# A change to a kernel

A Trainium2 kernel in Tile for eight cores. Each change is traced through the code before it is run; then its result is given, and at the end why.

## The inputs

From the reference program:

~~~python
D_MODEL = 1024
BATCH = 1
SEQ = 512
DEPTH = 1
SB_HEADS = 8
SB_HEAD_DIM = 64
SB_BLOCK = 128
DN_HEADS = 4
DN_KEY_DIM = 128
DN_VALUE_DIM = 128
DN_CONV = 4
DN_CHUNK = 64
D_FF = 2816
N_MOD = 9
EPS = 1e-6
SB_W = SB_HEADS * SB_HEAD_DIM
DN_QK_W = DN_HEADS * DN_KEY_DIM
DN_V_W = DN_HEADS * DN_VALUE_DIM
IN_SPLITS = (SB_W, SB_W, SB_W, DN_QK_W, DN_QK_W, DN_V_W, DN_V_W, DN_HEADS, DN_HEADS, D_MODEL, D_MODEL)
IN_WIDTH = 3 * SB_W + 2 * DN_QK_W + 2 * DN_V_W + 2 * DN_HEADS + 2 * D_MODEL
kernel_name = "hybrid_stickbreak_gdn_macaron_adaln"
_drawn_inputs = setup_float32
def setup_float32(seed: int = 0) -> dict:
    key = jax.random.key(0)
    ks = jax.random.split(key, 24)
    nrm = lambda k, shape, fan_in: jax.random.normal(k, shape, jnp.float32) * (fan_in ** -0.5)
    gain = lambda k, shape: 1.0 + 0.02 * jax.random.normal(k, shape, jnp.float32)
    dt = jnp.exp(jax.random.uniform(ks[14], (DEPTH, DN_HEADS), jnp.float32, np.log(1e-3), np.log(1e-1)))
    return {
        "x": jax.random.normal(ks[0], (BATCH, SEQ, D_MODEL), jnp.float32),
        "c": jax.random.normal(ks[1], (BATCH, D_MODEL), jnp.float32),
        "w_ada": nrm(ks[2], (DEPTH, D_MODEL, N_MOD * D_MODEL), D_MODEL),
        "b_ada": 0.02 * jax.random.normal(ks[3], (DEPTH, N_MOD * D_MODEL), jnp.float32),
        "g_ffn1": gain(ks[4], (DEPTH, D_MODEL)),
        "w_ffn1_in": nrm(ks[5], (DEPTH, D_MODEL, 2 * D_FF), D_MODEL),
        "w_ffn1_out": nrm(ks[6], (DEPTH, D_FF, D_MODEL), D_FF),
        "g_mix": gain(ks[7], (DEPTH, D_MODEL)),
        "w_in": nrm(ks[8], (DEPTH, D_MODEL, IN_WIDTH), D_MODEL),
        "g_q_sb": gain(ks[9], (DEPTH, SB_HEAD_DIM)),
        "g_k_sb": gain(ks[10], (DEPTH, SB_HEAD_DIM)),
        "w_conv": nrm(ks[11], (DEPTH, DN_CONV, 2 * DN_QK_W + DN_V_W), DN_CONV),
        "a_log": jnp.log(jax.random.uniform(ks[12], (DEPTH, DN_HEADS), jnp.float32, 1.0, 16.0)),
        "dt_bias": dt + jnp.log(-jnp.expm1(-dt)),
        "g_dn_out": gain(ks[13], (DEPTH, DN_VALUE_DIM)),
        "w_up_sb": nrm(ks[15], (DEPTH, SB_W, D_MODEL), SB_W),
        "w_up_dn": nrm(ks[16], (DEPTH, DN_V_W, D_MODEL), DN_V_W),
        "w_out": nrm(ks[17], (DEPTH, D_MODEL, D_MODEL), D_MODEL),
        "g_ffn2": gain(ks[18], (DEPTH, D_MODEL)),
        "w_ffn2_in": nrm(ks[19], (DEPTH, D_MODEL, 2 * D_FF), D_MODEL),
        "w_ffn2_out": nrm(ks[20], (DEPTH, D_FF, D_MODEL), D_FF),
    }
def setup_float32(seed=0):
    import zlib
    import numpy as np
    out = dict(_drawn_inputs(seed))
    spreads = {}
    factors = {'g_ffn1': 6.603,
     'g_mix': 5.443,
     'g_q_sb': 32.003,
     'g_k_sb': 32.314,
     'g_dn_out': 24.198,
     'g_ffn2': 21.437}
    for name, (base, spread) in spreads.items():
        noise = np.random.default_rng([zlib.crc32(name.encode()), seed]).standard_normal(out[name].shape)
        drawn = base * np.exp(spread * noise) if base else spread * noise
        out[name] = __import__('jax').numpy.asarray(drawn.astype(out[name].dtype))
    for name, factor in factors.items():
        out[name] = (out[name] * factor).astype(out[name].dtype)
    return out
def setup_inputs():
    return {k: jnp.asarray(v).astype(jnp.bfloat16) for k, v in setup_float32(0).items()}
~~~

## The kernel

This version passes the check below.

~~~python
import numpy as np
import ml_dtypes
import concourse.bass as bass
import concourse.tile as tile
from concourse import mybir
bf = mybir.dt.bfloat16
f32 = mybir.dt.float32
AF = mybir.ActivationFunctionType
ALU = mybir.AluOpType
ACT_E = mybir.EngineType.Activation
SP_E = mybir.EngineType.SP
G8 = [list(range(8))]
EPS = 1e-6
FK = [(0, 128), (128, 128), (256, 96)]
def input_shard_spec():
    ax = ("core_a", "core_b", "hbm")
    return {
        "w_ffn1_out": (None, ax, None),
        "w_ffn2_out": (None, ax, None),
        "w_ada": (None, ax, None),
        "c": (None, ax),
    }
BANKS = dict(
    pma=[0], pmb=[4], tp=[1, 2, 3, 4], rp=[5], pB=[6], rp2=[4], hp=[4], pab=[0, 5, 6, 1], pa=[2], pb=[3],
    po=[0, 5, 6, 1, 2, 3, 0, 5], pr=[6, 1], pq=[4], pf=[4, 2], wps=[5], wpt=[1],
    pba=[1], pk0=[0], pk1=[4], pk2=[5], pqk=[7], pvz=[6], pgb=[2], pgc=[1], pc=[3], pss=[1], pkk=[4],
    pD0=[1], pD1=[4], pP=[2], ptk=[0], pkq=[5], ptv=[3], pqn=[6], pks=[0], prr=[5], pvt=[3],
    zp=[7, 6, 0], lp=[6, 7, 0], pY=[2, 1], pM=[4], pE=[2], pS=[1], pO=[3], pf_=[4], pys=[2],
    pus=[6], pud=[4], pw=[7])
def _consts():
    i = np.arange(128)
    ident = np.eye(128)
    incl = (i[:, None] <= i[None, :]) * 1.0
    ut = (i[:, None] > i[None, :]) * 1.0
    blk = ((i[:, None] // 64) == (i[None, :] // 64)) * 1.0
    sel = np.zeros((128, 128))
    sel[64 + np.arange(64), np.arange(64)] = 1.0
    nmask = np.where(i[:, None] < i[None, :], 0.0, -1e30)
    lv = []
    for b in (1, 2, 4, 8, 16, 32, 64):
        jb, ib = i[:, None] // b, i[None, :] // b
        lv.append(-1.0 * ((jb % 2 == 0) & (ib == jb + 1)))
    arr = np.concatenate([ident, incl, ut, blk, sel, nmask] + lv + [ident] * 4 + [-ident], axis=1)
    return arr.astype(ml_dtypes.bfloat16), incl.astype(np.float32)
def kernel(tc, ins, outs):
    nc = tc.nc
    V, S, P, T = nc.vector, nc.scalar, nc.gpsimd, nc.tensor
    out = outs[0]
    cb_np, cf_np = _consts()
    cb_d = nc.inline_tensor(cb_np, name="cst_b")
    cf_d = nc.inline_tensor(cf_np, name="cst_f")
    with tc.sbuf_pool(name="sb", bufs=1) as pool, tc.psum_pool(name="ps", bufs=1) as pp, \
            tc.manual_schedule(engines={ACT_E, SP_E, mybir.EngineType.PE, mybir.EngineType.DVE}):
        def st(shape, dt, name, tag=None):
            return pool.tile(shape, dt, name=name, tag=tag or name)
        uses = {}
        def ps(shape, dt, name):
            seq = BANKS[name]
            uses[name] = uses.get(name, -1) + 1
            return pp.tile(shape, dt, name=name, tag="b%d" % seq[uses[name] % len(seq)])
        def mm(o, l, r, a, z, skip=False):
            T.matmul(o, lhsT=l, rhs=r, start=a, stop=z, skip_group_check=skip)
        def keep_warm(rhs, n, name="wps"):
            wps = ps([128, 512], f32, name)
            for _ in range(n):
                mm(wps[:, 0:rhs.shape[1]], rhs[:, 0:128], rhs, True, True)
        def after(load, trig):
            tc.add_manual_dep(load.ins, trig.ins.name,
                              mybir.DependencyInfo(mybir.DependencyClass.Sync, mybir.DependencyReason.DATA),
                              reason="load yields the DMA queues to the exchange")
        D = nc.sync.dma_start
        S.preload_act_table_set("natural_log_exp_and_others")
        ccol = st([128, 1], bf, "ccol")
        D(out=ccol[:], in_=ins["c"].rearrange("o p -> p o"))
        wa = st([128, 9216], bf, "wa", "t_wa")
        D(out=wa[:, 0:2048], in_=ins["w_ada"][0][:, 0:2048])
        cb = st([128, cb_np.shape[1]], bf, "cb")
        ident = cb[:, 0:128]
        m_incl, m_ut, m_blk, m_sel, m_neg = (cb[:, 128 * k:128 * k + 128] for k in range(1, 6))
        lvm = [cb[:, 768 + 128 * k:896 + 128 * k] for k in range(7)]
        ident4 = cb[:, 768 + 896:768 + 896 + 512]
        nident = cb[:, 2176:2304]
        xt = st([128, 4, 1024], bf, "xt", "t_xt")
        xsrc = ins["x"][0].rearrange("(b p) d -> p b d", p=128)
        S.dma_start(out=cb[:, 0:128], in_=cb_d[:, 0:128])
        D(out=xt[:, 0], in_=xsrc[:, 0])
        S.dma_start(out=xt[:, 1], in_=xsrc[:, 1])
        D(out=xt[:, 2], in_=xsrc[:, 2])
        S.dma_start(out=xt[:, 3], in_=xsrc[:, 3])
        rows = st([96, 128], bf, "rows")
        rows2 = st([14, 128], bf, "rows2")
        for k, n in enumerate(("g_ffn1", "g_mix", "g_ffn2")):
            D(out=rows[8 * k:8 * k + 8], in_=ins[n][0].rearrange("(k p) -> k p", p=128))
        D(out=rows[24:96], in_=ins["b_ada"][0].rearrange("(k p) -> k p", p=128))
        pid = nc.sync.partition_id()
        h = pid // 2
        par = pid % 2
        oth = (1 - par) * 64
        w1 = st([128, 8, 2, 352], bf, "w1", "t_w")
        w1s = ins["w_ffn1_in"][0].rearrange("(k p) n -> p k n", p=128)
        w1o = st([128, 3, 1024], bf, "w1o", "t_wo")
        nhalf = st([128, 4], f32, "nhalf")
        phalf = st([128, 4], f32, "phalf")
        ones = st([128, 128], bf, "ones")
        onesf = st([128, 128], f32, "onesf")
        epst = st([128, 1], f32, "epst")
        one1 = st([128, 1], f32, "one1")
        epf = st([128, 1], f32, "epf")
        V.memset(ones[:], 1.0)
        V.memset(epst[:], EPS)
        V.memset(one1[:], 1.0)
        V.memset(onesf[:], 1.0)
        P.memset(phalf[:], 0.5)
        P.memset(epf[:], 16.0 * 128.0 * EPS * EPS)
        zeros = st([128, 512], bf, "zeros")
        P.memset(zeros[:], 0.0)
        cs = st([128, 4], f32, "cs")
        chl = st([128, 2], bf, "chl")
        S.activation(cs[:, 0:1], ccol[:], AF.Exp, scale=-1.0)
        V.tensor_scalar(cs[:, 1:2], cs[:, 0:1], 1.0, None, op0=ALU.add)
        V.reciprocal(cs[:, 2:3], cs[:, 1:2])
        V.tensor_tensor(cs[:, 3:4], cs[:, 2:3], ccol[:], op=ALU.mult)
        V.tensor_copy(chl[:, 0:1], cs[:, 3:4])
        V.tensor_tensor(chl[:, 1:2], cs[:, 3:4], chl[:, 0:1], op=ALU.subtract)
        def ada(b0, b1, name):
            nb = b1 - b0
            pm = ps([128, nb, 2], f32, "pm" + name)
            for b in range(nb):
                mm(pm[:, b], wa[:, 128 * (b0 + b):128 * (b0 + b) + 128], chl[:], True, True)
            mine = st([128, nb], f32, "mm" + name)
            V.tensor_reduce(mine[:], pm[:], axis=mybir.AxisListType.X, op=ALU.add)
            every = st([128, 8, nb], f32, "me" + name)
            with tc.collective(replica_groups=G8, shared_outs=[every[:]], sems=1) as cc:
                inc = cc.remote_dma_broadcast_einops(every[:], mine[:], remote_sem=cc.sems[0],
                                                     repeat="R p f -> S p R f")
                cc.wait_inc(cc.sems[0], inc, acquire=[every[:]])
                trig = cc.last_trigger
            return every, trig
        def ada_sum(every, nb, name):
            red = st([128, nb], f32, "mr" + name)
            V.tensor_reduce(red[:], every[:].rearrange("p r b -> p b r"), axis=mybir.AxisListType.X, op=ALU.add)
            return red
        ev0, trig_a = ada(0, 16, "a")
        for q in range(4):
            for ab in (0, 1):
                dl = D(out=w1[:, 2 * q:2 * q + 2, ab],
                       in_=w1s[:, 2 * q:2 * q + 2, bass.ds(pid * 352 + 2816 * ab, 352)])
                if q == 0 and ab == 0:
                    after(dl, trig_a)
        D(out=wa[:, 2048:9216], in_=ins["w_ada"][0][:, 2048:9216])
        D(out=cb[:, 128:], in_=cb_d[:, 128:])
        cvs = ins["w_conv"][0]
        D(out=rows2[0:4], in_=cvs[:, bass.ds(h * 128 + 512, 128)])
        D(out=rows2[4:8], in_=cvs[:, bass.ds(h * 128, 128)])
        D(out=rows2[8:12, 0:64], in_=cvs[:, bass.ds(h * 128 + oth + 1024, 64)])
        D(out=rows2[8:12, 64:128], in_=cvs[:, bass.ds(pid * 64 + 1024, 64)])
        D(out=rows2[12:13, 0:64], in_=ins["g_q_sb"][:, :])
        D(out=rows2[12:13, 64:128], in_=ins["g_k_sb"][:, :])
        D(out=rows2[13:14, 0:64], in_=ins["g_dn_out"][0:1, bass.ds(oth, 64)])
        D(out=rows2[13:14, 64:128], in_=ins["g_dn_out"][0:1, bass.ds(par * 64, 64)])
        xo = st([64, 1024], bf, "xo")
        D(out=xo[:], in_=ins["x"][0][bass.ds(pid * 64, 64), :])
        D(out=w1o[:, 0:2], in_=ins["w_ffn1_out"][0][0:256].rearrange("(k p) n -> p k n", p=128))
        D(out=w1o[0:96, 2], in_=ins["w_ffn1_out"][0][256:352])
        cf = st([128, 128], f32, "cf")
        D(out=cf[:], in_=cf_d[:, :])
        al = st([128, 2], bf, "al")
        D(out=al[:, 0:1], in_=ins["a_log"][0:1, bass.ds(h, 1)].partition_broadcast(128))
        D(out=al[:, 1:2], in_=ins["dt_bias"][0:1, bass.ds(h, 1)].partition_broadcast(128))
        wsrc = ins["w_in"][0].rearrange("(k p) n -> p k n", p=128)
        wkq = st([128, 8, 3, 128], bf, "wkq")
        wvz = st([128, 8, 128], bf, "wvz")
        wba = st([128, 8, 2], bf, "wba")
        wqk = st([128, 8, 128], bf, "wqk")
        wr = st([128, 8, 2, 128], bf, "wr")
        D(out=wba[:, :, 0:1], in_=wsrc[:, :, bass.ds(h + 3584, 1)])
        D(out=wba[:, :, 1:2], in_=wsrc[:, :, bass.ds(h + 3588, 1)])
        D(out=wkq[:, :, 0], in_=wsrc[:, :, bass.ds(h * 128 + 2048, 128)])
        D(out=wkq[:, :, 1], in_=wsrc[:, :, bass.ds(h * 128 + 1536, 128)])
        D(out=wkq[:, :, 2, 0:64], in_=wsrc[:, :, bass.ds(h * 128 + oth + 2560, 64)])
        D(out=wkq[:, :, 2, 64:128], in_=wsrc[:, :, bass.ds(pid * 64 + 2560, 64)])
        D(out=wvz[:, :, 0:64], in_=wsrc[:, :, bass.ds(pid * 64 + 1024, 64)])
        D(out=wvz[:, :, 64:128], in_=wsrc[:, :, bass.ds(pid * 64 + 3072, 64)])
        D(out=wqk[:, :, 0:64], in_=wsrc[:, :, bass.ds(pid * 64, 64)])
        D(out=wqk[:, :, 64:128], in_=wsrc[:, :, bass.ds(pid * 64 + 512, 64)])
        ss = st([128, 8], f32, "ss")
        V.memset(ss[:], 0.0)
        junk = st([128, 2, 1024], bf, "junk", "t_part0")
        rx = st([128, 4], f32, "rx")
        rB = st([128, 512], f32, "rB")
        def sqv(b, o, n, col):
            V.scalar_tensor_tensor(junk[:, 1, o:o + n], xt[:, b, o:o + n], 1.0, xt[:, b, o:o + n],
                                   op0=ALU.mult, op1=ALU.mult, accum_out=ss[:, col:col + 1])
        def gains(red, b0, jsh, jsc, gofs, name):
            g = st([128, 8], f32, "g" + name)
            t = st([128, 16], f32, "gt_" + name)
            V.tensor_tensor(t[:, 0:8], red[:, 8 * jsc - b0:8 * jsc - b0 + 8], vecs[:, 24 + 8 * jsc:32 + 8 * jsc], op=ALU.add)
            V.scalar_tensor_tensor(g[:], t[:, 0:8], 1.0, vecs[:, gofs:gofs + 8], op0=ALU.add, op1=ALU.mult)
            V.tensor_tensor(t[:, 8:16], red[:, 8 * jsh - b0:8 * jsh - b0 + 8], vecs[:, 24 + 8 * jsh:32 + 8 * jsh], op=ALU.add)
            return g, t[:, 8:16]
        S.activation(junk[:, 0], xt[:, 0], AF.Square, accum_out=ss[:, 0:1])
        sqv(1, 0, 1024, 1)
        sqv(3, 0, 1024, 3)
        S.activation(junk[:, 0, 0:512], xt[:, 2, 0:512], AF.Square, accum_out=ss[:, 2:3])
        sqv(2, 512, 512, 4)
        V.tensor_tensor(ss[:, 2:3], ss[:, 2:3], ss[:, 4:5], op=ALU.add)
        rp = ps([128, 128], bf, "rp")
        tps = []
        for j in range(4):
            tp = ps([128, 2, 512], bf, "tp")
            tps.append(tp)
        for b in (1, 0, 3, 2):
            for k in range(8):
                T.transpose(tps[k // 2][:, k % 2, 128 * b:128 * b + 128], xt[:, b, 128 * k:128 * k + 128], ident)
            if b == 3:
                T.transpose(rp[:, 0:96], rows[0:96, :], ident[0:96, 0:96])
        vecs = st([128, 128], f32, "vecs")
        V.tensor_copy(vecs[:, 0:96], rp[:, 0:96])
        S.activation(rx[:], ss[:, 0:4], AF.Ln, scale=1.0 / 1024, bias=epst[:])
        S.activation(rx[:], rx[:], AF.Exp, scale=-0.5)
        rxh = st([128, 2, 4], bf, "rxh")
        V.tensor_copy(rxh[:, 0], rx[:])
        V.tensor_tensor(rxh[:, 1], rx[:], rxh[:, 0], op=ALU.subtract)
        dgx = st([128, 2, 4, 128], bf, "dgx", "t_ggb")
        for i in (0, 1):
            V.tensor_tensor(dgx[:, i], ident.unsqueeze(1).to_broadcast([128, 4, 128]),
                            rxh[:, i].unsqueeze(2).to_broadcast([128, 4, 128]), op=ALU.mult)
        r0 = ada_sum(ev0, 16, "a")
        g1, s1 = gains(r0, 0, 0, 1, 0, "1")
        keep_warm(xt[:, 2, 0:512], 2)
        pB = ps([128, 512], f32, "pB")
        for i in (0, 1):
            mm(pB[:], ones[:], dgx[:, i].rearrange("p b t -> p (b t)"), i == 0, i == 1)
        S.copy(rB[:, 0:256], pB[:, 0:256])
        V.tensor_copy(rB[:, 256:512], pB[:, 256:512])
        u1 = st([128, 8, 512], bf, "u1", "t_u1")
        u1f = st([128, 2, 512], f32, "u1f", "t_part1")
        for k in range(8):
            V.scalar_tensor_tensor(u1f[:, k % 2], tps[k // 2][:, k % 2], g1[:, k:k + 1], rB[:], op0=ALU.mult, op1=ALU.mult)
            S.activation(u1[:, k], u1f[:, k % 2], AF.Identity, bias=s1[:, k:k + 1])
        S.preload_act_table_set("silu_and_others")
        def ffn(uk, win, wout, name, mid=None, gate=None):
            hid = st([128, 3, 512], bf, "hid" + name, "t_hid")
            sil = st([128, 3, 512], f32, "sil" + name, "t_sil")
            def act(m, w, pa, pb):
                S.activation(sil[0:w, m], pa[0:w], AF.Silu)
                V.tensor_tensor(hid[0:w, m], sil[0:w, m], pb[0:w], op=ALU.mult)
            acc = [ps([128, 512], f32, "pab") for _ in range(4)]
            for k in range(8):
                for i in range(4):
                    mm(acc[i][:], win[:, k, i % 2, 128 * (i // 2):128 * (i // 2) + 128], uk(k), k == 0, k == 7)
            act(0, 128, acc[0], acc[1])
            act(1, 128, acc[2], acc[3])
            pa = ps([128, 512], f32, "pa")
            pb = ps([128, 512], f32, "pb")
            for k in range(8):
                mm(pa[0:96], win[:, k, 0, 256:352], uk(k), k == 0, k == 7)
            for k in range(8):
                mm(pb[0:96], win[:, k, 1, 256:352], uk(k), k == 0, k == 7)
            act(2, 96, pa, pb)
            S.preload_act_table_set("natural_log_exp_and_others")
            parts = [st([128, 8, 4, 64], bf, "part%d%s" % (i, name), "t_part%d" % i) for i in (0, 1)]
            recvs = [st([128, 8, 4, 64], bf, "recv%d%s" % (i, name), "t_recv%d" % i) for i in (0, 1)]
            for grp in ((0, 1, 2, 3), (4, 5, 6, 7)):
                i = grp[0] // 4
                pos = [ps([128, 512], f32, "po") for _ in grp]
                for n in grp:
                    for k in (0, 1):
                        mm(pos[n % 4][:], wout[:, k, 128 * n:128 * n + 128], hid[:, k], k == 0, False)
                for n in grp:
                    mm(pos[n % 4][:], wout[0:96, 2, 128 * n:128 * n + 128], hid[0:96, 2], False, True)
                    src = pos[n % 4][:].rearrange("p (s t) -> p s t", s=8)
                    if n % 2 and gate is not None:
                        V.tensor_scalar(parts[i][:, :, n % 4], src, gate[:, n:n + 1], None, op0=ALU.mult)
                    elif n % 2:
                        V.tensor_copy(parts[i][:, :, n % 4], src)
                    else:
                        S.activation(parts[i][:, :, n % 4], src, AF.Copy,
                                     scale=1.0 if gate is None else gate[:, n:n + 1])
                if i == 0 and mid is not None:
                    mid()
            trigs = []
            with tc.collective(replica_groups=G8, shared_outs=[r[:] for r in recvs], sems=2) as cc:
                for i in (0, 1):
                    inc = cc.remote_dma_broadcast_einops(
                        recvs[i][:].rearrange("p r n t -> p r (n t)"), parts[i][:].rearrange("p r n t -> p r (n t)"),
                        remote_sem=cc.sems[i], rearrange="R p S f -> S p R f")
                    cc.wait_inc(cc.sems[i], inc, acquire=[recvs[i][:]])
                    trigs.append(cc.last_trigger)
            return recvs, trigs
        def bcn(ap, n=4):
            return ap.unsqueeze(2).to_broadcast([128, n, 64])
        def rsum(i, recvs, gate, hprev, hn):
            pr = ps([128, 4, 64], f32, "pr")
            for r in range(8):
                mm(pr[:], ident, recvs[i][:, r], r == 0, r == 7)
            if gate is None:
                V.tensor_tensor(hn[:, 4 * i:4 * i + 4], pr[:], hprev[:, 4 * i:4 * i + 4], op=ALU.add)
                return
            t = st([128, 4, 64], f32, "rt" + hn.name, "t_rt%d" % i)
            V.tensor_tensor(t[:], pr[:], bcn(gate[:, 4 * i:4 * i + 4]), op=ALU.mult)
            V.tensor_tensor(hn[:, 4 * i:4 * i + 4], t[:], hprev[:, 4 * i:4 * i + 4], op=ALU.add)
        def norm_gather(hn, g, s, name, produce):
            sq = st([128, 8, 64], bf, "sq" + name, "t_sq")
            hg = st([128, 8, 64], f32, "hg" + name, "t_hg")
            pq = ps([128, 64], f32, "pq")
            for i in (0, 1):
                produce(i)
                sl = slice(4 * i, 4 * i + 4)
                S.activation(sq[:, sl], hn[:, sl], AF.Square)
                P.tensor_tensor(hg[:, sl], hn[:, sl], bcn(g[:, sl]), op=ALU.mult)
            for k in range(8):
                mm(pq[:], ones[:], sq[:, k], k == 0, k == 7)
            keep_warm(sq[:].rearrange("p n t -> p (n t)"), 7)
            rb = st([128, 64], f32, "rb" + name, "t_rb")
            S.activation(rb[:], pq[:], AF.Ln, scale=1.0 / 1024, bias=epst[:])
            S.activation(rb[:], rb[:], AF.Exp, scale=-0.5)
            un = [st([128, 4, 64], bf, "un%d%s" % (i, name), "t_un%d" % i) for i in (0, 1)]
            ug = [st([128, 8, 4, 64], bf, "ug%d%s" % (i, name), "t_ug%d" % i) for i in (0, 1)]
            for i in (0, 1):
                sl = slice(4 * i, 4 * i + 4)
                V.tensor_tensor(hg[:, sl], hg[:, sl], rb[:].unsqueeze(1).to_broadcast([128, 4, 64]), op=ALU.mult)
                V.tensor_tensor(un[i][:], hg[:, sl], bcn(s[:, sl]), op=ALU.add)
            keep_warm(un[1][:].rearrange("p n t -> p (n t)"), 8)
            trig = None
            with tc.collective(replica_groups=G8, shared_outs=[ug[0][:], ug[1][:]], sems=2) as cc:
                for i in (0, 1):
                    inc = cc.remote_dma_broadcast_einops(
                        ug[i][:].rearrange("p r n t -> p r (n t)"), un[i][:].rearrange("p n t -> p (n t)"),
                        remote_sem=cc.sems[i], repeat="R p f -> S p R f")
                    cc.wait_inc(cc.sems[i], inc, acquire=[ug[i][:]])
                    trig = cc.last_trigger
            return (lambda k: ug[k // 4][:, :, k % 4]), ug, trig
        h0 = st([128, 8, 64], f32, "h0")
        md = {}
        def mid1():
            md["ev"] = ada(16, 72, "b")[0]
            rp2 = ps([128, 128], bf, "rp2")
            T.transpose(rp2[:, 0:14], rows2[0:14, :], ident[0:14, 0:14])
            V.tensor_copy(vecs[:, 96:110], rp2[:, 0:14])
            hp = ps([128, 8, 64], bf, "hp")
            for k in range(8):
                T.transpose(hp[:, k], xo[:, 128 * k:128 * k + 128], ident[0:64, 0:64])
            V.tensor_copy(h0[:], hp[:])
        rc1, trg1 = ffn(lambda k: u1[:, k], w1, w1o, "1", mid=mid1)
        r1 = ada_sum(md["ev"], 56, "b")
        for nm, j, sc in (("gt1", 2, 0.5), ("gt2", 5, 0.5), ("gt3", 8, 0.5)):
            g = st([128, 8], f32, nm)
            V.tensor_tensor(g[:], r1[:, 8 * j - 16:8 * j - 8], vecs[:, 24 + 8 * j:32 + 8 * j], op=ALU.add)
            V.tensor_scalar(g[:], g[:], sc, None, op0=ALU.mult)
            md[nm] = g
        md["2"] = gains(r1, 16, 3, 4, 8, "2")
        md["3"] = gains(r1, 16, 6, 7, 16, "3")
        gt1, gt2, gt3 = md["gt1"], md["gt2"], md["gt3"]
        dg = st([128, 12, 128], bf, "dg")
        for k in range(12):
            P.tensor_scalar(dg[:, k], ident, vecs[:, 96 + k:97 + k], None, op0=ALU.mult)
        gqk = st([128, 1], f32, "gqk")
        V.tensor_copy(gqk[:], vecs[:, 108:109])
        V.tensor_scalar(gqk[0:64], vecs[0:64, 108:109], 0.125, None, op0=ALU.mult)
        gdn = st([128, 1], f32, "gdn")
        V.tensor_scalar(gdn[:], vecs[:, 109:110], 0.5, None, op0=ALU.mult)
        pads = []
        for i in range(3):
            pd = st([128, 515], bf, "pad%d" % i)
            P.memset(pd[:, 0:3], 0.0)
            pads.append(pd)
        Pz = st([128, 6, 4, 128], bf, "Pz")
        P.memset(Pz[:], 0.0)
        nea = st([128, 2], f32, "nea")
        V.tensor_copy(nea[:, 1:2], al[:, 1:2])
        S.activation(nea[:, 0:1], al[:, 0:1], AF.Exp)
        V.tensor_scalar(nea[:, 0:1], nea[:, 0:1], -1.0, None, op0=ALU.mult)
        h1 = st([128, 8, 64], f32, "h1")
        def prod1(i):
            rsum(i, rc1, gt1, h0, h1)
            if i == 0:
                keep_warm(rc1[0][:].rearrange("p r n t -> p (r n t)")[:, 0:512], 3)
        u2, ug2, trg2 = norm_gather(h1, md["2"][0], md["2"][1], "u2", prod1)
        dl = D(out=wr[:, :, 0], in_=wsrc[:, :, bass.ds(pid * 128 + 3592, 128)])
        after(dl, trg2)
        D(out=wr[:, :, 1], in_=wsrc[:, :, bass.ds(pid * 128 + 4616, 128)])
        wup = st([128, 8, 1024], bf, "wup", "t_wa")
        D(out=wup[0:64], in_=ins["w_up_sb"][0].rearrange("(r p) n -> p r n", p=64))
        D(out=wup[64:128], in_=ins["w_up_dn"][0].rearrange("(r p) n -> p r n", p=64))
        wo = st([128, 8, 1024], bf, "wo", "t_wout")
        D(out=wo[:], in_=ins["w_out"][0].rearrange("(k p) n -> p k n", p=128))
        w2 = st([128, 8, 2, 352], bf, "w2", "t_w")
        w2s = ins["w_ffn2_in"][0].rearrange("(k p) n -> p k n", p=128)
        w2o = st([128, 3, 1024], bf, "w2o", "t_wo")
        for ab in (0, 1):
            D(out=w2[:, :, ab], in_=w2s[:, :, bass.ds(pid * 352 + 2816 * ab, 352)])
        D(out=w2o[:, 0:2], in_=ins["w_ffn2_out"][0][0:256].rearrange("(k p) n -> p k n", p=128))
        D(out=w2o[0:96, 2], in_=ins["w_ffn2_out"][0][256:352])
        def p3(t):
            return t.rearrange("p (r t) -> p r t", r=8)
        def c4(t):
            return t.rearrange("p (c t) -> p c t", c=4)
        def bc(a):
            return a.unsqueeze(2).to_broadcast([128, 4, 128])
        def stream(p, w):
            for k in range(8):
                mm(p3(p[:]), w[:, k], u2(k), k == 0, k == 7)
                yield
        def draw(it, n):
            for _ in range(n):
                next(it, None)
        kqv = st([128, 3, 512], bf, "kqv")
        kqs = st([128, 2, 512], bf, "kqs")
        pba = ps([128, 4, 2], f32, "pba")
        pkqv = [ps([128, 512], f32, "pk%d" % i) for i in range(3)]
        pvz = ps([128, 512], f32, "pvz")
        pqk = ps([128, 512], f32, "pqk")
        sk, sq_, sv = (stream(pkqv[i], wkq[:, :, i]) for i in range(3))
        svz = stream(pvz, wvz)
        sqk = stream(pqk, wqk)
        def ba_half(half):
            for tb in range(4):
                for q in (0, 1):
                    for k in range(4 * half, 4 * half + 4):
                        mm(pba[64 * q:64 * q + 64, tb], ug2[half][:, 2 * tb + q, k % 4], wba[:, k], False, k == 7, True)
        mm(pba[:].rearrange("p a b -> p (a b)"), zeros[:, 0:128], zeros[:, 0:8], True, False, True)
        ba_half(0)
        draw(sk, 4)
        draw(sq_, 4)
        ba_half(1)
        draw(sk, 4)
        draw(sq_, 4)
        aa = st([128, 4], f32, "aa")
        ab_ = st([128, 4], f32, "ab_")
        beta = st([128, 4], f32, "beta")
        gg = st([128, 4], f32, "gg")
        ggb = st([128, 4, 128], f32, "ggb", "t_ggb")
        V.tensor_scalar(aa[:], pba[:, :, 1], nea[:, 1:2], None, op0=ALU.add)
        S.activation(ab_[:], aa[:], AF.Abs)
        S.activation(ab_[:], ab_[:], AF.Exp, scale=-1.0)
        S.activation(ab_[:], ab_[:], AF.Ln, bias=one1[:])
        S.activation(beta[:], pba[:, :, 0], AF.Exp, scale=-1.0)
        S.preload_act_table_set("exp_and_others")
        V.scalar_tensor_tensor(gg[:], aa[:], 0.0, ab_[:], op0=ALU.max, op1=ALU.add)
        V.tensor_scalar(gg[:], gg[:], nea[:, 0:1], None, op0=ALU.mult)
        V.tensor_copy(ggb[:], bc(gg[:]))
        V.tensor_copy(pads[0][:, 3:515], pkqv[0][:])
        V.tensor_scalar(beta[:], beta[:], 1.0, None, op0=ALU.add)
        V.reciprocal(beta[:], beta[:])
        pgc = ps([128, 4], f32, "pgc")
        mm(pgc[:], cf[:], gg[:], True, True)
        pgb = ps([128, 4, 128], f32, "pgb")
        for c in range(4):
            mm(pgb[:, c], ggb[:, c], cf[:], True, True)
        gc = st([128, 4], f32, "gc")
        egc = st([128, 4], f32, "egc")
        da = st([128, 4, 128], f32, "da")
        mx = st([128, 4096], bf, "mx", "t_xt")
        E_ = c4(mx[:, 0:512])
        ETS = c4(mx[:, 512:1024])
        LT = c4(mx[:, 1024:1536])
        AT = c4(mx[:, 1536:2048])
        RH = mx[:, 2048:3072].rearrange("p (c a t) -> p c a t", c=4, a=2)
        Y = mx[:, 3072:4096].rearrange("p (c a t) -> p c a t", c=4, a=2)
        egB = st([128, 4, 128], bf, "egB")
        egl = st([128, 4], f32, "egl")
        V.tensor_copy(gc[:], pgc[:])
        for c in range(4):
            V.tensor_scalar(da[:, c], pgb[:, c], gc[:, c:c + 1], 0.0, op0=ALU.subtract, op1=ALU.min)
        S.copy(pads[1][:, 3:515], pkqv[1][:])
        def conv_mm(i):
            pc = ps([128, 512], f32, "pc")
            def go():
                for j in range(4):
                    mm(pc[:], dg[:, 4 * i + j], pads[i][:, j:j + 512], j == 0, j == 3)
                    yield
            return pc, go()
        def conv_post(i, pc):
            th_ = st([128, 512], f32, "thc%d" % i, "t_thc%d" % (i % 2))
            S.activation(th_[:], pc[:], AF.Tanh, scale=0.5)
            return lambda: V.scalar_tensor_tensor(kqv[:, i], th_[:], 1.0, pc[:], op0=ALU.add, op1=ALU.mult)
        pc0, cv0 = conv_mm(0)
        draw(cv0, 4)
        draw(sv, 4)
        draw(svz, 4)
        S.activation(E_, da[:], AF.Exp)
        P.tensor_tensor(ETS, E_, m_incl.unsqueeze(1).to_broadcast([128, 4, 128]), op=ALU.mult)
        conv_post(0, pc0)()
        V.tensor_tensor(kqs[:, 0], kqv[:, 0], kqv[:, 0], op=ALU.mult)
        S.activation(egc[:], gc[:], AF.Exp)
        S.activation(egB[:], pgb[:], AF.Exp)
        S.activation(egl[:], pgb[:, :, 127], AF.Exp)
        pkk = ps([128, 4, 128], f32, "pkk")
        for c in range(4):
            kc = kqv[:, 0, 128 * c:128 * c + 128]
            mm(pkk[:, c], kc, kc, True, True)
        draw(svz, 1)
        pss = ps([128, 4], f32, "pss")
        for c in range(4):
            mm(pss[:, c:c + 1], kqs[:, 0, 128 * c:128 * c + 128], ones[:, 0:1], True, True)
        sse = st([128, 4], f32, "sse")
        V.tensor_scalar(sse[:], pss[:], 4.0 * EPS, None, op0=ALU.add)
        Sj = st([128, 4], f32, "Sj")
        V.reciprocal(Sj[:], sse[:])
        V.tensor_tensor(Sj[:], Sj[:], beta[:], op=ALU.mult)
        for c in range(4):
            V.scalar_tensor_tensor(LT[:, c], pkk[:, c], Sj[:, c:c + 1], ETS[:, c], op0=ALU.mult, op1=ALU.mult)
        Nl = st([128, 7, 4, 128], bf, "Nl", "t_u1")
        for l in range(7):
            (P if l else V).tensor_tensor(Nl[:, l], LT, lvm[l].unsqueeze(1).to_broadcast([128, 4, 128]), op=ALU.mult)
        nk = st([128, 4], f32, "nk")
        P.tensor_tensor(nk[:], sse[:], phalf[:], op=ALU.pow)
        kdf = st([128, 4], f32, "kdf")
        V.tensor_tensor(kdf[:], ETS[:, :, 127], Sj[:], op=ALU.mult)
        pc1, cv1 = conv_mm(1)
        draw(cv1, 4)
        sttq = conv_post(1, pc1)
        ptk = ps([128, 4, 128], bf, "ptk")
        for c in range(4):
            T.transpose(ptk[:, c], kqv[:, 0, 128 * c:128 * c + 128], ident)
        Kd = st([128, 4, 128], bf, "Kd")
        def rhk(c):
            S.activation(RH[:, c, 1], ptk[:, c], AF.Copy, scale=egc[:, c:c + 1])
            S.activation(Kd[:, c], ptk[:, c], AF.Copy, scale=kdf[:, c:c + 1])
        rhk(0)
        draw(sv, 2)
        pD = []
        Dsb = []
        for g in (0, 1):
            d = ps([128, 2, 2, 128], f32, "pD%d" % g)
            mm(d[:].rearrange("p a c t -> p (a c t)"), ident, ident4, True, False, True)
            pD.append(d)
        for g in (0, 1):
            for c in (0, 1):
                mm(pD[g][:, 0, c], Nl[:, 0, 2 * g + c], ident, False, False, True)
                mm(pD[g][:, 1, c], ident, Nl[:, 0, 2 * g + c], False, False, True)
            dsb = st([128, 2, 2, 128], bf, "Dsb%d" % g)
            Dsb.append(dsb)
        V.tensor_copy(Dsb[0][:], pD[0][:])
        S.copy(Dsb[1][:], pD[1][:])
        draw(sv, 2)
        S.copy(pads[2][:, 3:515], pkqv[2][:])
        sttq()
        def halves(ap, l, e):
            return ap.rearrange("p (j e b) -> p j e b", e=2, b=1 << l)[:, :, e]
        def halves2(ap, l, e):
            return ap.rearrange("p c (j e b) -> p c j e b", e=2, b=1 << l)[:, :, :, e]
        pPt = ps([128, 2, 2, 64], f32, "pP")
        def lv_p(g, l):
            for c in (0, 1):
                mm(pPt[:, g, c].rearrange("p (j b) -> p j b", b=1 << l), Nl[:, l, 2 * g + c],
                   halves(Dsb[g][:, 0, c], l, 0), True, True, True)
        def lv_z(g, l):
            V.tensor_copy(halves2(Pz[:, l - 1, 2 * g:2 * g + 2], l, 0),
                          pPt[:, g].rearrange("p c (j b) -> p c j b", b=1 << l))
        def lv_u(g, l):
            pz = Pz[:, l - 1, 2 * g:2 * g + 2]
            for c in (0, 1):
                if l < 6:
                    mm(halves(pD[g][:, 0, c], l, 0), Dsb[g][:, 1, c], halves(pz[:, c], l, 0), False, False, True)
                mm(halves(pD[g][:, 1, c], l, 1), pz[:, c], halves(Dsb[g][:, 1, c], l, 1), False, l == 6, True)
        def lv_c(g, l):
            for a in ((0, 1) if l < 6 else (1,)):
                V.tensor_copy(halves2(Dsb[g][:, a], l, a), halves2(pD[g][:, a], l, a))
        def level(l, fills=()):
            f = list(fills) + [None] * 4
            def fill(i):
                if f[i] is not None:
                    f[i]()
            lv_z(0, l)
            fill(0)
            lv_u(0, l)
            if l > 1:
                lv_c(1, l - 1)
            fill(1)
            lv_p(1, l)
            lv_c(0, l)
            fill(2)
            if l < 6:
                lv_p(0, l + 1)
            lv_z(1, l)
            fill(3)
            lv_u(1, l)
            if l == 6:
                lv_c(1, 6)
        def D_(*its):
            def go():
                for it, n in its:
                    draw(it, n)
            return go
        lv_p(0, 1)
        level(1, [D_((svz, 1)), D_((svz, 2)), lambda: (draw(sqk, 2), sttq()), D_((sqk, 1))])
        for c in range(1, 4):
            rhk(c)
        gz = st([128, 512], f32, "gz")
        S.activation(gz[64:128], pvz[64:128], AF.Tanh, scale=0.5)
        pc2, cv2 = conv_mm(2)
        level(2, [D_((cv2, 1)), D_((cv2, 1)), D_((cv2, 2)), D_((sqk, 1))])
        sttv = conv_post(2, pc2)
        S.preload_act_table_set("natural_log_exp_and_others")
        QgT = st([128, 512], bf, "QgT")
        P.tensor_tensor(QgT[:], kqv[:, 1], egB[:].rearrange("p c t -> p (c t)"), op=ALU.mult)
        def gz_stt():
            V.scalar_tensor_tensor(gz[64:128], gz[64:128], 1.0, pvz[64:128], op0=ALU.add, op1=ALU.mult)
        level(3, [D_((sqk, 2)), D_((sqk, 2)), gz_stt])
        qks = st([128, 512], bf, "qks")
        S.activation(qks[:], pqk[:], AF.Square)
        vT = st([64, 512], bf, "vT")
        S.copy(vT[:], pvz[0:64])
        pkq = ps([128, 4, 128], f32, "pkq")
        def kq_mm():
            for c in range(4):
                mm(pkq[:, c], kqv[:, 0, 128 * c:128 * c + 128], kqv[:, 1, 128 * c:128 * c + 128], True, True)
        def at(*cs):
            for c in cs:
                V.scalar_tensor_tensor(AT[:, c], pkq[:, c], Sj[:, c:c + 1], ETS[:, c], op0=ALU.mult, op1=ALU.mult)
        pqn = ps([128, 512], f32, "pqn")
        rqk = st([128, 512], f32, "rqk", "t_ggb")
        def qn_mm():
            mm(pqn[:], m_blk, qks[:], True, True)
            S.activation(rqk[:], pqn[:], AF.Ln, scale=1.0 / 64, bias=epst[:])
            S.activation(rqk[:], rqk[:], AF.Exp, scale=-0.5)
        level(4, [kq_mm, lambda: (qn_mm(), at(0, 1)), lambda: at(2, 3)])
        S.activation(kqs[:, 1], kqv[:, 1], AF.Square, scale=float(np.sqrt(4.0 * 16384.0 * EPS)))
        prr = ps([128, 512], f32, "prr")
        sr0 = stream(prr, wr[:, :, 0])
        ptv = ps([128, 4, 128], bf, "ptv")
        qkn = st([128, 512], bf, "qkn")
        def tv_mm():
            for c in range(4):
                T.transpose(ptv[:, c], kqv[:, 2, 128 * c:128 * c + 128], ident)
        pks = ps([64, 512], f32, "pks")
        kn = st([64, 512], bf, "kn")
        def ks_mm():
            mm(pks[:], m_sel[:, 0:64], qkn[:], True, True)
            S.copy(kn[:], pks[:])
        level(5, [D_((sr0, 1)),
                  lambda: (draw(sr0, 1), V.scalar_tensor_tensor(qkn[:], pqk[:], gqk[:, 0:1], rqk[:], op0=ALU.mult, op1=ALU.mult)),
                  lambda: (draw(sr0, 1), ks_mm()), lambda: (draw(sr0, 1), sttv())])
        banks = [[(3, 0), (1, 128)], [(2, 0)], [(0, 0)]]
        sbt = {}
        sbn = {}
        sbl = {}
        def sb_scores(bi):
            w = sum(512 - 128 * b for b, _ in banks[bi])
            zp = ps([128, w], f32, "zp")
            for b, o in banks[bi]:
                wb = 512 - 128 * b
                mm(zp[:, o:o + wb], kn[:, 128 * b:128 * b + 128], qkn[0:64, 128 * b:512], True, False, True)
                mm(zp[:, o:o + 128], ident, m_neg, False, True, True)
            ls = st([128, w], f32, "ls%d" % bi, "t_ls%d" % bi)
            rp_ = st([128, w], f32, "rp%d" % bi, "t_rp%d" % bi)
            sp_ = st([128, w], bf, "sp%d" % bi)
            nl_ = st([128, w], bf, "nl%d" % bi)
            S.activation(ls[:], zp[:], AF.Abs)
            S.activation(ls[:], ls[:], AF.Exp, scale=-1.0)
            S.activation(ls[:], ls[:], AF.Ln, bias=one1[:])
            S.activation(rp_[:], zp[:], AF.Relu)
            if bi < 2:
                P.tensor_tensor(sp_[:], rp_[:], ls[:], op=ALU.add)
            wt_ = st([128, w], bf, "wT%d" % bi)
            for b, o in banks[bi]:
                sbt[b] = (sp_, nl_, wt_, o)
            sbn[bi] = (sp_, nl_, zp, ls, rp_, wt_)
        def sb_nl(bi):
            sp_, nl_, zp, ls, rp_, _ = sbn[bi]
            if bi == 2:
                V.tensor_tensor(sp_[:], rp_[:], ls[:], op=ALU.add)
            V.scalar_tensor_tensor(nl_[:], zp[:], 0.0, ls[:], op0=ALU.min, op1=ALU.subtract)
        def sb_weights_mm(bi):
            w = sum(512 - 128 * b for b, _ in banks[bi])
            lp = ps([128, w], f32, "lp")
            for b, o in banks[bi]:
                wb = 512 - 128 * b
                sp_, nl_, wt_, _ = sbt[b]
                mm(lp[:, o:o + wb], nident, nl_[:, o:o + wb], True, False, True)
                mm(lp[:, o:o + wb], m_ut, sp_[:, o:o + wb], False, b == 3, True)
                for b2 in range(b + 1, 4):
                    s2_, _, _, o2 = sbt[b2]
                    mm(lp[:, o + 128 * (b2 - b):o + wb], ones[:], s2_[:, o2:o2 + 512 - 128 * b2], False, b2 == 3, True)
            sbl[bi] = lp
        def sb_weights_exp(bi):
            S.activation(sbn[bi][5][:], sbl[bi][:], AF.Exp, scale=-1.0)
        level(6, [lambda: (tv_mm(), sb_scores(0)), None, lambda: sb_scores(1), D_((sr0, 1))])
        for c in range(4):
            S.activation(RH[:, c, 0], ptv[:, c], AF.Copy, scale=nk[:, c:c + 1])
        draw(sr0, 3)
        rs = st([128, 8, 2, 64], bf, "rs", "t_recv1")
        pYs = []
        for g in (0, 1):
            pY = ps([128, 2, 2, 128], f32, "pY")
            for c in (0, 1):
                mm(pY[:, c].rearrange("p a d -> p (a d)"), Dsb[g][:, 1, c],
                   RH[:, 2 * g + c].rearrange("p a d -> p (a d)"), True, True)
            pYs.append(pY)
        sb_scores(2)
        pM = ps([128, 2, 128], f32, "pM")
        MT = st([128, 2, 128], bf, "MT")
        Sts = [None]
        def y_copy(g, a):
            V.tensor_copy(Y[:, 2 * g:2 * g + 2, a], pYs[g][:, :, a])
        def mt(c):
            mm(pM[:, c - 1], Y[:, c, 1], Kd[:, c], True, True)
            V.scalar_tensor_tensor(MT[:, c - 1], ident, egl[:, c:c + 1], pM[:, c - 1], op0=ALU.mult, op1=ALU.subtract)
        def state(c):
            pS = ps([128, 128], f32, "pS")
            mm(pS[:], Kd[:, c], Y[:, c, 0], True, c == 0)
            if c:
                mm(pS[:], MT[:, c - 1], Sts[c][:], False, True)
            stt = st([128, 128], bf, "St%d" % (c + 1))
            V.tensor_copy(stt[:], pS[:])
            Sts.append(stt)
        y_copy(0, 1)
        y_copy(0, 0)
        y_copy(1, 1)
        y_copy(1, 0)
        mt(1)
        state(0)
        mt(2)
        pE = ps([128, 3, 128], f32, "pE")
        for c in range(3):
            mm(pE[:, c], Y[:, c + 1, 1], AT[:, c + 1], True, True)
        pvt = ps([128, 4, 64], bf, "pvt")
        for c in range(4):
            T.transpose(pvt[:, c], vT[:, 128 * c:128 * c + 128], ident[0:64, 0:64])
        state(1)
        QeT = st([128, 3, 128], bf, "QeT")
        V.tensor_tensor(QeT[:], QgT[:, 128:512].rearrange("p (c t) -> p c t", c=3), pE[:], op=ALU.subtract)
        vsb = st([128, 4, 64], bf, "vsb")
        V.tensor_copy(vsb[:], pvt[:])
        state(2)
        pO = ps([128, 4, 128], f32, "pO")
        for c in range(4):
            mm(pO[:, c], Y[:, c, 0], AT[:, c], True, c == 0)
            if c:
                mm(pO[:, c], Sts[c][:], QeT[:, c - 1], False, True)
        sb_nl(0)
        sb_nl(1)
        S.copy(rs[:, :, 0], p3(prr[:]))
        prr = ps([128, 512], f32, "prr")
        sr1 = stream(prr, wr[:, :, 1])
        draw(sr1, 4)
        sb_weights_mm(1)
        draw(sr1, 4)
        pOf = pO[:].rearrange("p c t -> p (c t)")
        sb_nl(2)
        sqo = st([128, 512], bf, "sqo")
        S.activation(sqo[:], pOf, AF.Square)
        V.scalar_tensor_tensor(gz[64:128], gz[64:128], gdn[64:128], pOf[64:128], op0=ALU.mult, op1=ALU.mult)
        sb_weights_exp(1)
        sb_weights_mm(0)
        sb_weights_exp(0)
        keep_warm(QgT[:], 2, "wpt")
        pf_ = ps([128, 512], f32, "pf_")
        mm(pf_[:], ones[:], kqs[:, 1], True, False)
        mm(pf_[:], ones[:], sqo[:], False, True)
        ff = st([128, 512], f32, "ff", "t_ls0")
        S.activation(ff[64:128], pf_[64:128], AF.Ln, scale=1.0 / 128, bias=epf[64:128])
        S.activation(ff[64:128], ff[64:128], AF.Exp, scale=-0.5)
        keep_warm(QgT[:], 3, "wpt")
        sb_weights_mm(2)
        sb_weights_exp(2)
        yT = st([128, 512], bf, "yT")
        V.tensor_tensor(yT[64:128], gz[64:128], ff[64:128], op=ALU.mult)
        S.preload_act_table_set("silu_and_others")
        keep_warm(QgT[:], 3, "wpt")
        pys = ps([64, 512], f32, "pys")
        for b in range(4):
            wb = 512 - 128 * b
            _, _, wt_, o = sbt[b]
            mm(pys[:, 128 * b:512], vsb[:, b], wt_[:, o:o + wb], b == 0, b == 3, True)
        V.tensor_copy(yT[0:64], pys[:])
        V.tensor_copy(rs[:, :, 1], p3(prr[:]))
        rrv = st([128, 8, 2, 64], bf, "rrv", "t_recv0")
        yr = st([128, 8, 64], bf, "yr")
        with tc.collective(replica_groups=G8, shared_outs=[rrv[:], yr[:]], sems=2) as cc:
            inc = cc.remote_dma_broadcast_einops(
                rrv[:].rearrange("p r n t -> p r (n t)"), rs[:].rearrange("p r n t -> p r (n t)"),
                remote_sem=cc.sems[0], rearrange="R p S f -> S p R f")
            cc.wait_inc(cc.sems[0], inc, acquire=[rrv[:]])
            inc = cc.remote_dma_broadcast_einops(
                yr[:], yT[:].rearrange("p (s t) -> p s t", s=8),
                remote_sem=cc.sems[1], rearrange="R p S f -> S p R f")
            cc.wait_inc(cc.sems[1], inc, acquire=[yr[:]])
        keep_warm(yT[:], 4, "wpt")
        th = st([128, 8, 2, 64], f32, "th", "t_sil")
        S.activation(th[:], rrv[:], AF.Tanh, scale=0.5)
        S.preload_act_table_set("natural_log_exp_and_others")
        m1 = st([128, 8, 64], f32, "m1", "t_part0")
        m2 = st([128, 8, 64], f32, "m2", "t_part1")
        mg = st([128, 8, 64], bf, "mg")
        pus = ps([128, 8, 64], f32, "pus")
        pud = ps([128, 8, 64], f32, "pud")
        pw = ps([128, 8, 64], f32, "pw")
        mm(pw[:].rearrange("p n t -> p (n t)"), zeros[:, 0:128], zeros[:], True, False, True)
        for i in (0, 1):
            sl = slice(4 * i, 4 * i + 4)
            for n in range(4 * i, 4 * i + 4):
                for r in range(8):
                    mm(pus[:, n], wup[0:64, r, 128 * n:128 * n + 128], yr[0:64, r], r == 0, r == 7, True)
            V.scalar_tensor_tensor(m1[:, sl], th[:, sl, 0], 1.0, pus[:, sl], op0=ALU.add, op1=ALU.mult)
            for n in range(4 * i, 4 * i + 4):
                for r in range(8):
                    mm(pud[:, n], wup[64:128, r, 128 * n:128 * n + 128], yr[64:128, r], r == 0, r == 7, True)
            V.scalar_tensor_tensor(m2[:, sl], th[:, sl, 1], 1.0, pud[:, sl], op0=ALU.add, op1=ALU.mult)
            V.tensor_tensor(mg[:, sl], m1[:, sl], m2[:, sl], op=ALU.add)
        for i in (0, 1):
            for n in range(8):
                for k in range(4 * i, 4 * i + 4):
                    mm(pw[:, n], wo[:, k, 128 * n:128 * n + 128], mg[:, k], False, k == 7, True)
        h2 = st([128, 8, 64], f32, "h2")
        h2t = st([128, 8, 64], f32, "h2t", "da")
        def prod2(i):
            sl = slice(4 * i, 4 * i + 4)
            V.tensor_tensor(h2t[:, sl], pw[:, sl], bcn(gt2[:, sl]), op=ALU.mult)
            V.tensor_tensor(h2[:, sl], h2t[:, sl], h1[:, sl], op=ALU.add)
        u3, _, _ = norm_gather(h2, md["3"][0], md["3"][1], "u3", prod2)
        S.preload_act_table_set("silu_and_others")
        rc2, _ = ffn(u3, w2, w2o, "2", gate=gt3)
        h3 = st([128, 8, 64], bf, "h3")
        fa = st([64, 2, 8, 512], bf, "fa", "t_wout")
        fos = []
        for i in (0, 1):
            rsum(i, rc2, None, h2, h3)
            pf = ps([64, 4, 128], bf, "pf")
            for n in range(4):
                T.transpose(pf[:, n], h3[:, 4 * i + n], ident)
            fo = st([64, 512], bf, "fo%d" % i)
            S.copy(fo[:], pf[:].rearrange("p n d -> p (n d)"))
            fos.append(fo)
        with tc.collective(replica_groups=G8, shared_outs=[fa[:]], sems=2) as cc:
            for i in (0, 1):
                inc = cc.remote_dma_broadcast_einops(fa[:, i], fos[i][:], remote_sem=cc.sems[i],
                                                     repeat="R p f -> S p R f")
                cc.wait_inc(cc.sems[i], inc, acquire=[fa[:, i]])
        osrc = out[0].rearrange("(r p) d -> p r d", p=64)
        for i in (0, 1):
            D(out=osrc[:, :, 512 * i:512 * i + 512], in_=fa[:, i])
~~~

## The check

Each version is built for the chip and then run in the instruction-level simulator with its race detector on. The run must end, and the outputs must be finite and agree with the reference within bounds. A version can fail by a data race, a semaphore race, a deadlock, NaN or inf, wrong values, a read of memory that it has not written, or a refusal by the build. The simulator fills memory that was never written with NaN and refuses most reads of bytes that still belong to an earlier tile. Tile gives a tile its slot at its first write; tiles of one tag take their slots in the order in which the code first writes them, while other ready work may be reordered; a deadlock over slots is found when the kernel is built.

## Change 1, to the kernel above

~~~diff
--- before.py
+++ after.py
@@ -598,7 +598,7 @@
         P.tensor_tensor(QgT[:], kqv[:, 1], egB[:].rearrange("p c t -> p (c t)"), op=ALU.mult)
         def gz_stt():
             V.scalar_tensor_tensor(gz[64:128], gz[64:128], 1.0, pvz[64:128], op0=ALU.add, op1=ALU.mult)
-        level(3, [D_((sqk, 2)), D_((sqk, 2)), gz_stt])
+        level(3, [D_((sqk, 2)), D_((sqk, 2)), sttv])
         qks = st([128, 512], bf, "qks")
         S.activation(qks[:], pqk[:], AF.Square)
         vT = st([64, 512], bf, "vT")
@@ -616,23 +616,21 @@
             mm(pqn[:], m_blk, qks[:], True, True)
             S.activation(rqk[:], pqn[:], AF.Ln, scale=1.0 / 64, bias=epst[:])
             S.activation(rqk[:], rqk[:], AF.Exp, scale=-0.5)
-        level(4, [kq_mm, lambda: (qn_mm(), at(0, 1)), lambda: at(2, 3)])
-        S.activation(kqs[:, 1], kqv[:, 1], AF.Square, scale=float(np.sqrt(4.0 * 16384.0 * EPS)))
-        prr = ps([128, 512], f32, "prr")
-        sr0 = stream(prr, wr[:, :, 0])
         ptv = ps([128, 4, 128], bf, "ptv")
-        qkn = st([128, 512], bf, "qkn")
         def tv_mm():
             for c in range(4):
                 T.transpose(ptv[:, c], kqv[:, 2, 128 * c:128 * c + 128], ident)
+        level(4, [kq_mm, lambda: (qn_mm(), at(0, 1)), lambda: (tv_mm(), at(2, 3))])
+        for c in range(4):
+            S.activation(RH[:, c, 0], ptv[:, c], AF.Copy, scale=nk[:, c:c + 1])
+        prr = ps([128, 512], f32, "prr")
+        sr0 = stream(prr, wr[:, :, 0])
+        qkn = st([128, 512], bf, "qkn")
         pks = ps([64, 512], f32, "pks")
         kn = st([64, 512], bf, "kn")
         def ks_mm():
             mm(pks[:], m_sel[:, 0:64], qkn[:], True, True)
             S.copy(kn[:], pks[:])
-        level(5, [D_((sr0, 1)),
-                  lambda: (draw(sr0, 1), V.scalar_tensor_tensor(qkn[:], pqk[:], gqk[:, 0:1], rqk[:], op0=ALU.mult, op1=ALU.mult)),
-                  lambda: (draw(sr0, 1), ks_mm()), lambda: (draw(sr0, 1), sttv())])
         banks = [[(3, 0), (1, 128)], [(2, 0)], [(0, 0)]]
         sbt = {}
         sbn = {}
@@ -677,10 +675,13 @@
             sbl[bi] = lp
         def sb_weights_exp(bi):
             S.activation(sbn[bi][5][:], sbl[bi][:], AF.Exp, scale=-1.0)
-        level(6, [lambda: (tv_mm(), sb_scores(0)), None, lambda: sb_scores(1), D_((sr0, 1))])
-        for c in range(4):
-            S.activation(RH[:, c, 0], ptv[:, c], AF.Copy, scale=nk[:, c:c + 1])
-        draw(sr0, 3)
+        level(5, [D_((sr0, 1)),
+                  lambda: (draw(sr0, 1), V.scalar_tensor_tensor(qkn[:], pqk[:], gqk[:, 0:1], rqk[:], op0=ALU.mult, op1=ALU.mult)),
+                  lambda: (draw(sr0, 1), ks_mm()), D_((sr0, 1))])
+        sb_scores(0)
+        level(6, [D_((sr0, 1)), lambda: (draw(sr0, 1), gz_stt()), None, D_((sr0, 1))])
+        sb_scores(1)
+        draw(sr0, 1)
         rs = st([128, 8, 2, 64], bf, "rs", "t_recv1")
         pYs = []
         for g in (0, 1):
@@ -689,7 +690,10 @@
                 mm(pY[:, c].rearrange("p a d -> p (a d)"), Dsb[g][:, 1, c],
                    RH[:, 2 * g + c].rearrange("p a d -> p (a d)"), True, True)
             pYs.append(pY)
+        S.copy(rs[:, :, 0], p3(prr[:]))
         sb_scores(2)
+        prr = ps([128, 512], f32, "prr")
+        sr1 = stream(prr, wr[:, :, 1])
         pM = ps([128, 2, 128], f32, "pM")
         MT = st([128, 2, 128], bf, "MT")
         Sts = [None]
@@ -719,27 +723,27 @@
         pvt = ps([128, 4, 64], bf, "pvt")
         for c in range(4):
             T.transpose(pvt[:, c], vT[:, 128 * c:128 * c + 128], ident[0:64, 0:64])
+        draw(sr1, 2)
         state(1)
+        draw(sr1, 2)
         QeT = st([128, 3, 128], bf, "QeT")
         V.tensor_tensor(QeT[:], QgT[:, 128:512].rearrange("p (c t) -> p c t", c=3), pE[:], op=ALU.subtract)
         vsb = st([128, 4, 64], bf, "vsb")
         V.tensor_copy(vsb[:], pvt[:])
+        sb_nl(0)
         state(2)
+        sb_nl(1)
+        draw(sr1, 2)
+        S.copy(rs[:, :, 1], p3(prr[:]))
         pO = ps([128, 4, 128], f32, "pO")
         for c in range(4):
             mm(pO[:, c], Y[:, c, 0], AT[:, c], True, c == 0)
             if c:
                 mm(pO[:, c], Sts[c][:], QeT[:, c - 1], False, True)
-        sb_nl(0)
-        sb_nl(1)
-        S.copy(rs[:, :, 0], p3(prr[:]))
-        prr = ps([128, 512], f32, "prr")
-        sr1 = stream(prr, wr[:, :, 1])
-        draw(sr1, 4)
         sb_weights_mm(1)
-        draw(sr1, 4)
         pOf = pO[:].rearrange("p c t -> p (c t)")
         sb_nl(2)
+        S.activation(kqs[:, 1], kqv[:, 1], AF.Square, scale=float(np.sqrt(4.0 * 16384.0 * EPS)))
         sqo = st([128, 512], bf, "sqo")
         S.activation(sqo[:], pOf, AF.Square)
         V.scalar_tensor_tensor(gz[64:128], gz[64:128], gdn[64:128], pOf[64:128], op0=ALU.mult, op1=ALU.mult)
@@ -766,7 +770,6 @@
             _, _, wt_, o = sbt[b]
             mm(pys[:, 128 * b:512], vsb[:, b], wt_[:, o:o + wb], b == 0, b == 3, True)
         V.tensor_copy(yT[0:64], pys[:])
-        V.tensor_copy(rs[:, :, 1], p3(prr[:]))
         rrv = st([128, 8, 2, 64], bf, "rrv", "t_recv0")
         yr = st([128, 8, 64], bf, "yr")
         with tc.collective(replica_groups=G8, shared_outs=[rrv[:], yr[:]], sems=2) as cc:
~~~

### Trace

1. The hunks in order.
 - Level 3: third fill `gz_stt` becomes `sttv` (reads `pc2`, bank 3; writes `kqv[:, 2]`). The read of `pvz` (bank 6) leaves this place.
 - Level 4: `ptv` (bank 3) and `tv_mm` move up, `tv_mm` runs in the third fill, and the four `RH[:, c, 0]` copies follow. The `kqs[:, 1]` square leaves. Level 5 leaves this spot.
 - Level 5 now stands after the `sb_` definitions, its last fill without `sttv`. `sb_scores(0)` (bank 7) comes between the levels. Level 6 has fills `sr0`, `sr0` plus `gz_stt`, None, `sr0`. Then come `sb_scores(1)` (bank 6) and one more `sr0`.
 - `S.copy(rs[:, :, 0], ...)` moves before `sb_scores(2)`; the second `prr` (bank 5) and `sr1` are created after it.
 - Three `draw(sr1, 2)` are placed around `state(1)` and after `sb_nl(1)`; `rs[:, :, 1]` is copied on ScalarE after the third. The two `draw(sr1, 4)` go.
 - The `kqs[:, 1]` square goes next to `sqo`.
 - The late VectorE copy of `rs[:, :, 1]` goes.

2. `sttv` in level 3. `pc2` is completed by level 2's fills, 1+1+2 = 4 draws of `cv2`, and `conv_post(2, pc2)` issues the Tanh after level 2. In level 3 the third fill runs `sttv`, so `kqv[:, 2]` is written one level before `tv_mm` reads it. This closes: the tile dependencies order PE after that VectorE write.

3. Bank 3. Does `ptv` get its slot? The last accessor of `pc2` is `sttv` in level 3, ahead of `tv_mm` in level 4. `ptv` is read by the four ScalarE copies after level 4, `pvt` is first written much later, and `pO` is first written after `vsb` has read `pvt`. The scale `nk` was written on GpSimd before level 1. Bank 3 closes.

4. Bank 6. `BANKS` gives `pvz=[6]`, `pqn=[6]`, `zp=[7, 6, 0]`, `lp=[6, 7, 0]`, and the pool has `bufs=1`, so tag `b6` has one slot. `pvz` is read by:
 - the ScalarE Tanh `S.activation(gz[64:128], pvz[64:128], AF.Tanh, scale=0.5)` before level 2,
 - `S.copy(vT[:], pvz[0:64])` after level 3,
 - `V.scalar_tensor_tensor(gz[64:128], gz[64:128], 1.0, pvz[64:128], ...)` inside `gz_stt`.
 The third reader was in level 3 and is now in level 6, second fill. Who next writes bank 6? `qn_mm` does: `mm(pqn[:], m_blk, qks[:], True, True)`, in level 4, second fill. The order is now `pqn` first write in level 4, last `pvz` read in level 6.

5. Question: can that read be brought forward on VectorE, so that the slot is freed in time? `tc.manual_schedule(engines={ACT_E, SP_E, ...PE, ...DVE})` names DVE and PE, so both keep the order of the code. The VectorE order from level 4 is: `lv_z(0, 4)`, `lv_c(1, 3)`, `at(0, 1)`, `lv_c(0, 4)`, `at(2, 3)`, `lv_z(1, 4)`, all of level 5, then in level 6 `lv_z(0, 6)` and only then, after the first `sr0` draw, `lv_u(0, 6)` on PE and `lv_c(1, 5)`, `gz_stt`.

6. The cycle by hand. PE in level 4 runs `kq_mm`, `lv_u(0, 4)`, then reaches the `pqn` matmul and waits for `b6`.
 - The slot waits for `pvz`'s release, which depends on all its accessors, `gz_stt` among them.
 - `gz_stt` stands behind `lv_z(1, 4)`, which copies `pPt[:, 1]` after `lv_p(1, 4)`. In `level`, fill(1) comes before `lv_p(1, l)`, so that matmul stands on PE behind the `pqn` matmul.
 - Hence the `pqn` matmul waits for `gz_stt`, `gz_stt` for `lv_z(1, 4)`, `lv_z(1, 4)` for `lv_p(1, 4)`, and that for the `pqn` matmul on the in-order PE queue.
 Nothing in the diff alters `BANKS` or creates another `pvz`, and the data of `gz_stt` being ready early does not help, since DVE order is fixed. The cycle is found from slots at build time.

7. A second strand of the same cycle: `qkn` in level 5 on VectorE needs `rqk`, which ScalarE computes from `pqn`; it too precedes `gz_stt`. So the wait would stand even without the `lv_z` strand.

8. Remaining places. `sr0` draws: level 5 gives 1+1+1+1 = 4, level 6 gives 1+1+1 = 3, the tail 1: total 8, the eight k steps of `stream`. It closes before `S.copy(rs[:, :, 0], ...)`. Bank 5 before it: `pkq` is last read by `at(2, 3)` in level 4, ahead of level 5's first draw.

9. `sr1` draws: 2 after `pvt`, 2 after `state(1)`, 2 after `sb_nl(1)`: total 6, and `stream` has 8 steps. No later draw of `sr1` is left; both `draw(sr1, 4)` are removed. So `prr` is copied to `rs[:, :, 1]` after k = 0..5, without k = 6 and 7 and without `stop`. The Trainium skill's page on PSUM says hardware allows a synchronised read in the middle of a group, so on its face the gate logits would be finite partial sums, a quarter of the contraction missing. That would reach `th[:, :, 1]` and then `m2`: a wrong-value fault, were the kernel to run. Whether the builder or simulator objects to the open group is not shown.

10. `sb_scores(0)` after level 5: `zp` bank 7 follows `pqk`, whose last reader is the `qkn` instruction in level 5; `kn` comes from `ks_mm` in the third fill. This closes. `sb_scores(1)` takes bank 6 after `pqn`, read by the `Ln` in `qn_mm`. `sb_scores(2)` takes bank 0 after `pks`, read by the `kn` copy. `sb_weights_mm(1)` takes bank 6 after `sb_nl(1)` has read that `zp`; `sb_weights_mm(0)` takes bank 7 after `sb_nl(0)`.

11. `kqs[:, 1]` is written by ScalarE before `sqo`, hence before the `pf_` matmul that reads it; its source `kqv[:, 1]` is unchanged. `rs` takes `t_recv1` after `rsum` is done with `rc1[1]`. `S.copy` out of PSUM is a legal ScalarE read. All close.

12. Weighing. Two faults stand: the slot cycle on bank 6 (step 6) and the two missing `sr1` steps (step 9). The cycle holds on the only order that the manual schedule permits, and it is met while the kernel is built, before any value is computed. The short stream would show only after the build. The forecast is a deadlock: the `pqn` matmul in level 4 waits for the slot of `pvz`, still to be read by `gz_stt` in level 6.

Verdict before the run: it deadlocks (chance of passing: 2 in 100).

### Result

The version deadlocked.

~~~text
concourse.bass_interp.DeadlockException: Deadlock detected!
Tile pqn_947 (needed by I-961, InstMatmult from kernel.py::62) is waiting for a slot of tag 'b6' of pool 'ps' (bufs=1); all of that tag's slots are held by pvz_646.
If the tiles on a line above must be live at the same time, raise bufs= for their tag or give some of them another tag.
Core 0, ins I-962, InstActivation from kernel.py::617 deadlocked waiting for instruction I-961, InstMatmult from kernel.py::62 to complete in instruction I-962
Core 0, ins I-963, InstActivation from kernel.py::618 deadlocked waiting for instruction I-962, InstActivation from kernel.py::617 to complete in instruction I-963
Core 0, ins I-966, InstMatmult from kernel.py::62 deadlocked waiting for instruction I-961, InstMatmult from kernel.py::62 to start in instruction I-966
Core 0, ins I-967, InstMatmult from kernel.py::62 deadlocked waiting for instruction I-966, InstMatmult from kernel.py::62 to start in instruction I-967
Core 0, ins I-970, InstMatmult from kernel.py::622 deadlocked waiting for instruction I-967, InstMatmult from kernel.py::62 to start in instruction I-970
Core 0, ins I-971, InstMatmult from kernel.py::622 deadlocked waiting for instruction I-970, InstMatmult from kernel.py::622 to start in instruction I-971
Core 0, ins I-972, InstMatmult from kernel.py::622 deadlocked waiting for instruction I-971, InstMatmult from kernel.py::622 to start in instruction I-972
Core 0, ins I-973, InstMatmult from kernel.py::622 deadlocked waiting for instruction I-972, InstMatmult from kernels/t
~~~

## Trying a fix

Step 6 found this fault: `pqn_947` is `pqn` of `qn_mm`, waiting at I-961 for the one slot of `b6`, and the holder `pvz_646` is `pvz`, still unread by `gz_stt` in level 6. The two `sr1` steps that step 9 found missing are mended too.

~~~diff
--- before.py
+++ after.py
@@ -599,5 +599,5 @@
         def gz_stt():
             V.scalar_tensor_tensor(gz[64:128], gz[64:128], 1.0, pvz[64:128], op0=ALU.add, op1=ALU.mult)
-        level(3, [D_((sqk, 2)), D_((sqk, 2)), sttv])
+        level(3, [D_((sqk, 2)), D_((sqk, 2)), sttv, gz_stt])
         qks = st([128, 512], bf, "qks")
         S.activation(qks[:], pqk[:], AF.Square)
@@ -680,5 +680,5 @@
                   lambda: (draw(sr0, 1), ks_mm()), D_((sr0, 1))])
         sb_scores(0)
-        level(6, [D_((sr0, 1)), lambda: (draw(sr0, 1), gz_stt()), None, D_((sr0, 1))])
+        level(6, [D_((sr0, 1)), D_((sr0, 1)), None, D_((sr0, 1))])
         sb_scores(1)
         draw(sr0, 1)
@@ -734,5 +734,5 @@
         state(2)
         sb_nl(1)
-        draw(sr1, 2)
+        draw(sr1, 4)
         S.copy(rs[:, :, 1], p3(prr[:]))
         pO = ps([128, 4, 128], f32, "pO")
~~~

With `gz_stt` as level 3's fourth fill and `vT` copied after that level, every read of `pvz` is queued before the `pqn` matmul, so `b6` is freed. `gz_stt` still runs once, after its Tanh. The `sr0` count stays 8, and `sr1` becomes 2+2+4 = 8 before its copy. Banks 0, 3, 5 and 7 close in code order. The remaining risk is a later cycle that the first deadlock hid; none was found by hand. Chance of passing: 91 in 100.

The patched version passed the check.

The pass confirms the three edits together: no cycle on `b6` is left, and no later deadlock showed. Neither hunk group was run alone, so the effect of the short `sr1` stream is unproven; the patched version was not run on a chip. The patch cures the fault for the check. It gives up only the late place of `gz_stt`. By the code, `pqn=[0]` would be another way out: bank 0 is free between the `rhk` reads of `ptk` and the first write of `pks`.

## Why change 1 failed

The deciding rule is in the code and the message: a tile waits for its tag's one slot until every access to the holder is done. Before the change, `gz_stt` ran in level 3 and `vT` was copied before level 4, so `pvz` was finished when `pqn` asked for bank 6. For `sr1`, the rule is in `stream`: the sum is complete only after eight draws, which the first kernel made before its `rs[:, :, 1]` copy.

On a chip. The build stops while the instructions are being ordered, so no program exists and nothing reaches a chip.

The trace in hindsight. The forecast was right. Steps 4 to 6 decided it, and the message names the same two tiles.

Step 9's second fault is real in the printed code, and the patched version mends it by making the last draw before the copy four steps. Its effect alone, wrong values or a refusal over an open group, was not run; the deadlock came first and leaves that doubt open.

To carry over. When the last read of a PSUM tile is moved later under a fixed engine order, look up the next tile of the same one-slot tag and check that the moved read does not depend, through data or through an engine's queue, on that tile's first write. A first write that stands earlier in the code only waits if nothing the read needs is behind it; it deadlocks when something is. When a stream's draws are redistributed, recount them up to the copy that consumes it.
